# A change to a kernel

A Trainium2 kernel in raw Bass. Each change is traced through the code before it is run; then its result is given, and at the end why.

## The inputs

From the reference program:

~~~python
D_MODEL = 1024
BATCH = 1
SEQ = 256
DEPTH = 2
DEC_BATCH = 8
DEC_SEQ = 16
PAST_LEN = 256
CHUNK = 64
N_A = DEPTH // 2
N_B = DEPTH - N_A
GMLP_BLOCK = 128
D_GATE = 2 * D_MODEL
N_SG = 8
SG_W = D_GATE // N_SG
N_HEADS = 8
NOPE_DIM = 64
ROPE_DIM = 32
V_DIM = 64
Q_RANK = 384
KV_RANK = 256
ROPE_THETA = 10000.0
Q_BLOCK = 128
SCALE = (NOPE_DIM + ROPE_DIM) ** -0.5
N_EGROUPS = 4
EXPERTS_PER_GROUP = 4
N_EXPERTS = N_EGROUPS * EXPERTS_PER_GROUP
TOP_K = 2
D_EXPERT = 512
EPS = 1e-6
NEG = -1e30
kernel_name = 'yoco_gmlp_mla_hmoe_stream_step'
~~~

The reference program's inputs, by name, type and shape:

~~~text
x_prompt: float32 [1, 256, 1024]
x_sample: float32 [8, 16, 1024]
cache_ckv: float32 [8, 256, 256]
cache_krope: float32 [8, 256, 32]
norm_mix: float32 [2, 1024]
norm_ffn: float32 [2, 1024]
gm_w_in: float32 [1, 1024, 4096]
gm_b_in: float32 [1, 4096]
gm_ln_g: float32 [1, 2048]
gm_ln_b: float32 [1, 2048]
gm_w_s: float32 [1, 8, 128, 128]
gm_b_s: float32 [1, 8, 128]
gm_w_out: float32 [1, 2048, 1024]
gm_b_out: float32 [1, 1024]
kv_norm: float32 [1024]
w_dkv: float32 [1024, 288]
kv_a_norm: float32 [256]
k_rope_norm: float32 [32]
w_uk: float32 [256, 8, 64]
w_uv: float32 [256, 8, 64]
k_nope_norm: float32 [64]
w_dq: float32 [1, 1024, 384]
q_a_norm: float32 [1, 384]
w_uq: float32 [1, 384, 8, 96]
q_nope_norm: float32 [1, 64]
q_rope_norm: float32 [1, 32]
w_o: float32 [1, 512, 1024]
moe_w_group: float32 [2, 1024, 4]
moe_b_group: float32 [2, 4]
moe_w_expert: float32 [2, 1024, 16]
moe_b_expert: float32 [2, 16]
moe_w1: float32 [2, 16, 1024, 512]
moe_w3: float32 [2, 16, 1024, 512]
moe_w2: float32 [2, 16, 512, 1024]
~~~

## The kernel

This version passes the check below. Parts that the changes do not touch are left out, as marked.

~~~python
from contextlib import ExitStack
import numpy as np
import concourse.bass as bass
from concourse import mybir
ALU = mybir.AluOpType
ACT = mybir.ActivationFunctionType
AX = mybir.AxisListType
F32 = mybir.dt.float32
F32R = mybir.dt.float32r
I32 = mybir.dt.int32
U32 = mybir.dt.uint32
P = 128
TILES = 3
SAMPLE = 2
TOK = TILES * P
# ... lines 16 to 21 left out
SEQ, DECB, DECS, PAST = 256, 8, 16, 256
# ... lines 23 to 40 left out
SENT = NE - KEPT
# ... lines 42 to 79 left out
def build(nc, A, O):
    top = ExitStack()
    with top:
# ... lines 83 to 100 left out
        ps = top.enter_context(nc.psum_tensor("ps", [P, 8, 512], F32))
# ... lines 102 to 183 left out
        v_mean, v_square, v_ready, h_mixed = map(sem, ["v_mean", "v_square", "v_ready", "h_mixed"])
# ... lines 185 to 261 left out
        def gm_vector(v):
# ... lines 263 to 312 left out
            for t in range(TILES):
# ... lines 314 to 317 left out
                nc.vector.tensor_tensor(h[:, t].rearrange("p (c n) -> p c n", c=2), h[:, t].rearrange("p (c n) -> p c n", c=2),
                                        ps[:, 2 * t:2 * t + 2], ALU.add).then_inc(h_mixed, 1)
                weigh_rows(v, 0, t)
# ... lines 321 to 598 left out
        both = sb("rt_both", [P, 2, TILES, NE], F32, moe)
# ... lines 600 to 607 left out
        hot = sb("rt_hot", [P, 2, TILES, CAP], F32, moe)
        ov = sb("rt_over", [P, 4, NE], F32, moe)
        ovb = sb("rt_over_block", [P, EXTRA, NE], F32, moe)
        ovb2 = sb("rt_over_block2", [P, EXTRA, NE], F32, moe)
        ovt = sb("rt_over_table", [P, 2 * EXTRA + 1], F32, moe)
        ovt_i = sb("rt_over_table_i", [P, 2 * EXTRA + 1], I32, moe)
        kept_hot = sb("rt_kept_hot", [CAP, KEPT, TOK], F32R, moe)
        near = tmp[:, :, 0:KEPT]
        kept = sb("rt_kept", [P, 2, TILES, KEPT], F32, moe)
        kept_w = sb("rt_kept_weight", [P, TILES, KEPT], F32, moe)
        kept_gate = sb("rt_kept_gate", [CAP, KEPT], F32, moe)
        sent_w = sb("rt_sent_weight", [P, 2, TILES], F32, moe)
        back_i = sb("rt_back_i", [P, 2 * TILES], U32, moe)
        moe.close()
        xT_rows = [rows[:, 3], spare[:, 0], rows[:, 3]]
        y_rows = [[rows[:, i] for i in range(4)] + [spare[:, i] for i in range(2)],
                  [raw[:, 0, i * D:(i + 1) * D] for i in range(4)] + [rows[:, i] for i in range(2)]]
        kept_y = low3[0:CAPS[1], 0:2 * D].rearrange("q (e x n) -> q e x n", e=1, x=2)
        SPREAD = [(0, 1), (2, 3), (4, 7)]
        BX, BA, BB, BH, BY, BR = 0, 2, 3, 4, 5, 7
        ROW_BANK = [[0, 2, 4], [2, 4, 0]]
        pad_written = sem("pad_written")
        rt_xn, rt_xT, rt_xTc, rt_logits = sem("rt_xn"), sem("rt_xT"), sem("rt_xTc"), sem("rt_logits")
        rt_exp, rt_picked, rt_rank = sem("rt_expd"), sem("rt_pickd"), sem("rt_rankd")
        rt_hot = sem("rt_hotd")
        rt_dst, rt_table, scattered = sem("rt_dstd"), sem("rt_table"), sem("scattered")
        x_loaded = [sem("x_loaded0"), sem("x_loaded1")]
        xT_done, xh_ready, xl_ready = sem("xT_done"), sem("xh_ready"), sem("xl_ready")
        silu_done, hid_done = sem("silu_done"), sem("hid_done")
        halves = sem("halves_copied")
        hT_done, hh_ready, hl_ready = sem("hT_done"), sem("hh_ready"), sem("hl_ready")
        y_out, y_stored, y_final = sem("y_out"), sem("y_stored"), sem("y_final")
        y_back, combined = [sem(f"y_back{t}") for t in range(TILES)], sem("combined")
        kept_T, kept_low, spread = sem("kept_T"), sem("kept_low"), sem("spread")
        over = [{k: sem(f"over{l}_{k}") for k in ("w", "x", "pe", "act", "hid", "st")} for l in range(2)]
        def at_least(eng, s, n):
            if not isinstance(n, int) or n > 0:
                eng.wait_ge(s, n)
        SLOT = [[2, 3, 4, 5, 0, 1], [0, 3, 4, 5, 1, 2]]
        RAW_BASE = [N_IN // 2 + N_OUT // 2] * 2 + [1] + [0] * 3
        def raw_count(l, slot, q):
            return RAW_BASE[slot] + NE // 2 * l + q + 1
        def w_in_expert(l, name, e):
            w = A[name][l, bass.ds(e, 1)]
            return w.rearrange("o (k p) n -> p (o k) n" if name == "moe_w2" else "o (p k) n -> p (o k) n", p=P)
        def moe_w_view(w, nk):
            return w.rearrange("p (k n) -> p k n", k=nk)
        def moe_sync(sp, l):
            m0, E0, S = M_MOE[l], NE * l, SLOT[l]
            def load(name, e, j, slot):
                if not (isinstance(j, int) and j < 6):
                    sp.wait_ge(w_used, m0 + j - 5)
                sp.dma_start(moe_w_view(w_raw[slot], KE if name == "moe_w2" else KD),
                             w_in_expert(l, name, e)).then_inc(raw_loaded[slot], 16)
            if l == 0:
                sp.wait_ge(utl_ready, PAIRS)
                load("moe_w1", 0, 0, S[0])
                load("moe_w3", 0, 1, S[1])
                sp.wait_ge(stored, V_STORED)
                load("moe_w1", 1, 2, S[2])
                load("moe_w3", 1, 3, S[3])
                sp.wait_ge(w_used, m0 - 1)
                load("moe_w2", 0, 4, S[4])
                sp.wait_ge(w_used, m0)
                load("moe_w1", 2, 5, S[5])
            else:
                sp.wait_ge(at_qTc, TILES)
                load("moe_w1", 0, 0, S[0])
                sp.wait_ge(sm_o, 1)
                load("moe_w3", 0, 1, S[1])
# ... lines 678 to 684 stand in the diff
                    load("moe_w1", e, 3 * e - 1, S[2 if par else 5])
                load("moe_w3", e, 3 * e, S[3 if par else 0])
                load("moe_w2", e - 1, 3 * e + 1, S[4 if par else 1])
            for e in range(2, 5):
                of_expert(e, e % 2)
            with sp.Fori(0, (NE - 6) // 2) as i:
                of_expert(2 * i + 5, 1)
                of_expert(2 * i + 6, 0)
            of_expert(NE - 1, 1)
            load("moe_w2", NE - 1, 3 * NE - 1, S[5])
            if l == 0:
                load_keys_up(sp)
            s, cap = over[l], CAPS[l]
            sp.wait_ge(rt_table, l + 1)
            n_over = sp.value_load(ovt_i[0:1, 2 * EXTRA:2 * EXTRA + 1], min_val=0, max_val=EXTRA)
            sp.sem_inc(s["st"], 16)
            with sp.If(n_over > 0):
                with sp.Fori(0, EXTRA) as i:
                    e = sp.value_load(ovt_i[0:1, bass.ds(i, 1)], min_val=0, max_val=NE - 1)
                    row = sp.value_load(ovt_i[0:1, bass.ds(i + EXTRA, 1)], min_val=0, max_val=SLOTS)
                    sp.wait_ge(y_stored, 16 * (E0 + SENT if l else NE))
                    sp.wait_ge(w_used, m0 + 3 * NE)
                    if l:
                        sp.wait_ge(spread, TILES)
                    at_least(sp, s["st"], 16 * i + 16)
                    sp.dma_start(rows[0:cap, 0, :], xrows[bass.ds(row, cap), :]).then_inc(s["x"], 16)
                    for slot, name in enumerate(("moe_w1", "moe_w3", "moe_w2")):
                        sp.dma_start(moe_w_view(raw[:, slot, :], KE if slot == 2 else KD),
                                     w_in_expert(l, name, e)).then_inc(s["w"], 16)
                    at_least(sp, s["act"], 5 * i + 5)
                    sp.dma_start(yrows[bass.ds(row, cap), :], rows[0:cap, 2, :]).then_inc(s["st"], 16)
                sp.wait_ge(s["st"], 16 * EXTRA + 16)
            if l == 0:
                load_row_weights(sp)
            sp.wait_ge(y_stored, 16 * (E0 + SENT if l else NE))
            sp.sem_inc(y_final, 1)
        def experts(eng, step, after=None):
            for e in range(5):
                step(e, e % 2, e // 2)
                if after and e in after:
                    after[e]()
            with eng.Fori(0, (NE - 6) // 2) as i:
                step(2 * i + 5, 1, i + 2)
                step(2 * i + 6, 0, i + 3)
            step(NE - 1, 1, NE // 2 - 1)
        def is_first(e):
            return isinstance(e, int) and e == 0
        def is_second(e):
            return isinstance(e, int) and e == 1
        def is_last(e):
            return isinstance(e, int) and e == NE - 1
        def moe_pool(g, l):
            cap = CAPS[l]
            if l == 0:
                g.dma_start(xrows[SLOTS:ROWS], A["x_prompt"][0, 0:CAP, :]).then_inc(pad_written, 16)
                g.wait_ge(gm_xn, 2 * TILES)
            g.dma_start(gain[:], A["norm_ffn"][l:l + 1, :].partition_broadcast(P)).then_inc(ld_gain, 16)
            g.wait_ge(rt_dst, l + 1)
            for t in range(TILES):
                for k in range(2):
                    g.indirect_dma_start(xrows[0:SLOTS], bass.IndirectOffsetOnAxis(ap=dst_i[:, TILES * k + t:TILES * k + t + 1], axis=0),
                                         rows[:, t], None).then_inc(scattered, 16)
            g.wait_ge(scattered, 16 * 2 * TILES * (l + 1))
            g.wait_ge(pad_written, 16)
            def load_x(e, par):
                row = g.value_load(first_i[0:1, bass.ds(e, 1)], min_val=0, max_val=SLOTS)
                g.wait_ge(xT_done, NE * l + (2 if isinstance(e, int) and e == 2 else e - 1))
                g.dma_start(rows[0:cap, par, :], xrows[bass.ds(row, cap), :]).then_inc(x_loaded[par], 16)
            for e in range(2, 4):
                load_x(e, e % 2)
# ... lines 755 to 786 left out
        def weigh_rows(v, l, t):
            if t == 0:
                v.wait_ge(ld_gain, 32 + 16 * l)
            v.wait_ge(h_mixed, TILES * l + t + 1)
            nc.vector.tensor_tensor(rows[:, t].rearrange("q (k p) -> q k p", k=KD), by_slice(h[:, t], KD), by_slice(gain[:], KD),
                                    ALU.mult).then_inc(rt_xn, 1)
# ... lines 793 to 883 left out
        def route_scalar(a, l):
            def square(t):
                a.wait_ge(h_mixed, TILES * l + t + 1)
# ... lines 887 to 953 left out
        def x_banks(cap, bank=BX):
            return ps[:, bank:bank + 2, 0:4 * CAP].rearrange("p b (k t) -> p b k t", t=CAP)[:, :, :, 0:cap]
        def h_bank(cap, bank=BH):
# ... lines 957 to 1074 left out
        def moe_vector(v, l):
# ... lines 1076 to 1129 left out
            def keep_rows():
                v.wait_ge(xT_done, E0 + 2)
                own, shape = spot[:, :, SENT:NE], [P, TILES, cap]
                for i in range(KEPT):
                    dve_link(v, nc.vector.tensor_tensor(hot[:, i, :, 0:cap], const[:, C_SLOT:C_SLOT + cap].unsqueeze(1).to_broadcast(shape),
                                                        own[:, :, i].unsqueeze(2).to_broadcast(shape), ALU.is_equal))
                dve_link(v, nc.vector.tensor_scalar(near, own, float(cap), None, ALU.is_le))
# ... lines 1137 to 1338 left out
        UNITS = [(0, 0, HEADS), (1, 0, HEADS // 2), (1, HEADS // 2, HEADS)]
        cTs = sb("at_cache_cT", [P, DECB, 2, KC], F32, at)
        krT = sb("at_krT", [QK, DECB + 1, KC], F32, at)
        psT = sb("at_psT", [P, 2, 4 * P], F32, at)
        new_rinv = sb("at_new_rinv", [P, P], F32, at)
        cTn = sb("at_cTn", [P, 2, P], F32, at)
        cqT = sb("at_cqT", [P, 3, P], F32, at)
        cst = sb("at_cache", [P, 2 * DECB, KVR + ROPE], F32, at)
        w_uk = sb("at_w_uk", [P, 2, HEADS * NOPE], F32, at)
        rinv = sb("at_rinv", [P, DECB, KC], F32, at)
        qa = sb("at_qa", [P, 2, DECB, HEADS * DECS], F32, at)
        sqT = qa[:].rearrange("p s b n -> p s (b n)")
        pcT = sb("at_pcT", [P, 2, HEADS, DECB, DECS], F32, at)
        wukT = pcT[0:QK].rearrange("p s h b q -> p (s h b q)").rearrange("p (h n) -> p h n", h=HEADS)
        gain2 = sb("at_gain", [P, D], F32, at)
        work = sb("at_work", [P, 4, D], F32, at)
        oT = sb("at_oT", [P, 4, TOK], F32, at)
        c_sb = sb("at_c", [P, TILES, KVR + ROPE], F32, at)
        q_sb = sb("at_q", [P, TILES, HEADS, QK], F32, at)
        kr = sb("at_krope", [P, TILES, ROPE], F32, at)
        rot = raw[:, 0, WCOL - 2 * 24 * 16:].rearrange("p (i n c) -> p i n c", i=2, c=ROPE // 2)
        g_kva, g_kr = sb("at_g_kva", [P, KVR], F32, at), sb("at_g_kr", [P, ROPE], F32, at)
        g_qr = sb("at_g_qr", [P, ROPE], F32, at)
        key_ms = gain2[:, 0:DECB * 2 * HEADS].rearrange("p (b n) -> p b n", b=DECB)
        g_qk = sb("at_g_qk", [QK, 3], F32, at)
        ast = sb("at_stat", [P, 64], F32, at)
        qT = sb("at_qT", [QK, 2, HEADS, P], F32, at)
        qTs = gain2[0:QK].rearrange("p (b n) -> p b n", b=DECB)
        turns = sb("at_turns", [P, 4, TILES, ROPE // 2], F32, at)
        kst = sb("at_kstat", [P, 3, HEADS], F32, at)
        kcat = sb("at_kcat", [P, 2, HEADS, QK], F32, at)
        cq_sb = kcat[:].rearrange("p a h n -> p (a h n)")[:, 0:TILES * QR].rearrange("p (t n) -> p t n", t=TILES)
        kTp = raw[0:QK, 1, 0:HEADS * SEQ].rearrange("p (h k) -> p h k", h=HEADS)
        vp = raw[:, 1, HEADS * SEQ:HEADS * SEQ + 2 * HEADS * VD].rearrange("p (t n) -> p t n", t=2)
        q_words = q_sb[:].rearrange("p t h n -> p (t h n)")
        s_sb = q_words[:, 0:DECB * KALL].rearrange("p (b k) -> p b k", b=DECB)
        sst = sb("at_sample_stat", [P, DECB, 3], F32, at)
        rmax = sb("at_rmax", [P, HEADS], F32, at)
        rsum = sb("at_rsum", [P, HEADS], F32, at)
        at.close()
        p_sb, pT = work[:, 0], work[:, 1]
        c_own = work[:, 2:4].rearrange("k a n -> k (a n)").rearrange("k (b r) -> k b r", b=DECB)
        w_dkv = raw[:, 0, 0:KD * (KVR + ROPE)].rearrange("p (k n) -> p k n", k=KD)
        w_dq = raw[:, 2, 0:KD * QR].rearrange("p (k n) -> p k n", k=KD)
        w_uv = raw[:, 1, KD * QR:].rearrange("p (k n) -> p k n", k=2)
        w_uq01 = raw[:, 1, 0:2 * HEADS * QK].rearrange("p (k n) -> p k n", k=2)
        w_uq2 = raw[:, 2, KD * QR:KD * QR + HEADS * QK]
        free0 = KD * (KVR + ROPE)
        cT = raw[:, 0, free0:free0 + 512].rearrange("p (a s t) -> p a s t", a=2, s=2)
        sq = raw[:, 0, free0 + 512:free0 + 1024]
        spread_ms = [psT[:].rearrange("p a n -> p (a n)"), sqT[:, 0]]
        w_o = raw[:, 2, :].rearrange("p (k n) -> p k n", k=4)
        ld_uq, ld_uv = sem("ld_uq"), sem("ld_uv")
        ld_atg, ld_wo = sem("ld_atg"), sem("ld_wo")
        ld_cache = [sem("ld_cache0"), sem("ld_cache1")]
        ch_T, ch_c, ch_K, ch_sq, ch_red, ch_norm = map(sem, ["ch_T", "ch_cd", "ch_K", "ch_sqd", "ch_redd", "ch_normd"])
        ch_spread, ch_turned, ch_rinv = map(sem, ["ch_spreadd", "ch_turned", "ch_rinvd"])
        w_scaled, row_inv, nw_copy = map(sem, ["w_scaledd", "row_invd", "nw_copy"])
        ld_uk = sem("ld_uk")
        qa_done, qa_copied = sem("qa_done"), sem("qa_copied")
        sm_s, sm_max, sm_exp, sm_p, sm_pT, sm_pTc, sm_pc, sm_pcc = map(
            sem, ["sm_s", "sm_maxd", "sm_expd", "sm_p", "sm_pT", "sm_pTc", "sm_pc", "sm_pcc"])
        sm_new, ld_own, own_zeroed = sem("sm_new"), sem("ld_own"), sem("own_zeroed")
        sm_o, pads_zeroed = sem("sm_o"), sem("pads_zeroed")
        at_xT, at_xc, at_proj, at_projc = map(sem, ["at_xTd", "at_xc", "at_proj", "at_projc"])
        at_lat, at_cqT, at_cqTc, at_qd, at_qc = map(
            sem, ["at_lat", "at_cqTd", "at_cqTc", "at_qd", "at_qc"])
        at_qn, at_qT, at_qTc = sem("at_qn"), sem("at_qTd"), sem("at_qTc")
        at_T, at_cTc, at_kv, at_sq, at_red, at_rt = map(sem, ["at_T", "at_cTc", "at_kv", "at_sqd", "at_red", "at_rt"])
        at_v, at_kcat, at_KT, at_kT = sem("at_v"), sem("at_kcatd"), sem("at_KT"), sem("at_kTd")
# ... lines 1409 to 1414 stand in the diff
            n = slice(8 * half, 8 * half + 8)
            sp.dma_start(cst[:, n, 0:KVR], A["cache_ckv"].rearrange("b (t p) r -> p (b t) r", p=P)[:, n]
                         ).then_inc(ld_cache[half], 16)
            sp.dma_start(cst[:, n, KVR:], A["cache_krope"].rearrange("b (t p) r -> p (b t) r", p=P)[:, n]
                         ).then_inc(ld_cache[half], 16)
        def load_keys_up(sp):
            sp.wait_ge(w_used, M_MOE[0] + 3 * NE - 3)
            sp.dma_start(w_uk[:], A["w_uk"].rearrange("(k p) h n -> p k (h n)", p=P)).then_inc(ld_uk, 16)
            load_cached(sp, 0)
            load_cached(sp, 1)
        def load_row_weights(sp):
            sp.wait_ge(w_used, M_MOE[0] + 3 * NE - 5)
            sp.dma_start(w_dq, A["w_dq"][0].rearrange("(p k) n -> p k n", p=P)).then_inc(ld_rows, 16)
            sp.wait_ge(w_used, M_MOE[0] + 3 * NE - 1)
            sp.dma_start(w_dkv, A["w_dkv"].rearrange("(p k) n -> p k n", p=P)).then_inc(ld_rows, 16)
            sp.wait_ge(w_used, M_MOE[0] + 3 * NE)
            up = A["w_uq"][0].rearrange("(p k) h n -> p k (h n)", p=P)
            sp.dma_start(w_uq01, up[:, 0:2]).then_inc(ld_uq, 16)
            sp.dma_start(w_uq2, up[:, 2]).then_inc(ld_uq, 16)
        def at_sync(sp):
            sp.dma_start(w_uv, A["w_uv"].rearrange("(k p) h n -> p k (h n)", p=P)).then_inc(ld_uv, 16)
            sp.wait_ge(at_qd, TILES)
            sp.dma_start(w_o, A["w_o"][0].rearrange("(k p) n -> p k n", p=P)).then_inc(ld_wo, 16)
        def at_pool(g):
            g.wait_ge(combined, TILES)
            g.dma_start(g_kva[:], A["kv_a_norm"].rearrange("(a n) -> a n", a=1).partition_broadcast(P)).then_inc(ld_atg, 16)
            g.dma_start(g_kr[:], A["k_rope_norm"].rearrange("(a n) -> a n", a=1).partition_broadcast(P)).then_inc(ld_atg, 16)
            g.dma_start(g_qr[:], A["q_rope_norm"].partition_broadcast(P)).then_inc(ld_atg, 16)
            g.dma_start(g_qk[0:NOPE, 0:1], A["q_nope_norm"][0].rearrange("(n a) -> n a", a=1),
                        allow_slow_non_contiguous=True).then_inc(ld_atg, 16)
            g.dma_start(g_qk[0:NOPE, 1:2], A["k_nope_norm"].rearrange("(n a) -> n a", a=1),
                        allow_slow_non_contiguous=True).then_inc(ld_atg, 16)
            g.wait_ge(at_lat, 2 * TILES + 1)
            for b in range(DECB):
                g.dma_start(c_own[P - DECS:P, b], c_sb[b * DECS:(b + 1) * DECS, SAMPLE, 0:KVR]).then_inc(ld_own, 16)
            nc.gpsimd.memset(c_own[0:P - DECS], 0.0).then_inc(own_zeroed, 1)
            for t in range(2):
                g.dma_start(O[2][0, t * P:(t + 1) * P, :], c_sb[:, t, 0:KVR]).then_inc(stored, 16)
                g.dma_start(O[3][0, t * P:(t + 1) * P, :], kr[:, t, :]).then_inc(stored, 16)
            g.dma_start(O[4].rearrange("b s r -> (b s) r"), c_sb[:, SAMPLE, 0:KVR]).then_inc(stored, 16)
            g.dma_start(O[5].rearrange("b s r -> (b s) r"), kr[:, SAMPLE, :]).then_inc(stored, 16)
        def rotate(v, x, out, c1, s1, c2, s2, shape):
            half = ROPE // 2
            x1, x2 = x[..., 0:half], x[..., half:ROPE]
            n = 1
            for w in shape[1:-1]:
                n *= w
            r = [rot[:, i, 0:n] if len(shape) == 3 else rot[:, i, 0:n].rearrange("p (t h) c -> p t h c", h=HEADS)
                 for i in range(2)]
            dve_link(v, nc.vector.tensor_tensor(r[0], x1, s1, ALU.mult))
            dve_link(v, nc.vector.tensor_tensor(r[1], x2, s2, ALU.mult))
            dve_link(v, nc.vector.tensor_tensor(out[..., 0:half], x1, c1, ALU.mult))
            dve_link(v, nc.vector.tensor_tensor(out[..., half:ROPE], x2, c2, ALU.mult))
            dve_link(v, nc.vector.tensor_tensor(out[..., 0:half], out[..., 0:half], r[1], ALU.subtract))
            return nc.vector.tensor_tensor(out[..., half:ROPE], out[..., half:ROPE], r[0], ALU.add)
        def at_vector(v):
            v.wait_ge(ld_rows, 32)
            nc.vector.tensor_tensor(w_dq, w_dq, g_in[:, KD:2 * KD].unsqueeze(2).to_broadcast([P, KD, QR]), ALU.mult
                                    ).then_inc(w_scaled, 1)
            nc.vector.tensor_tensor(w_dkv, w_dkv, g_in[:, 0:KD].unsqueeze(2).to_broadcast([P, KD, KVR + ROPE]), ALU.mult
                                    ).then_inc(w_scaled, 1)
            nc.vector.memset(krT[0:NOPE], 0.0).then_inc(pads_zeroed, 1)
            nc.vector.memset(wukT[NOPE:QK], 0.0).then_inc(pads_zeroed, 1)
            key_squares(v, 0)
            key_squares(v, 1)
            for t in range(TILES):
                combine_rows(v, 0, t, wts, combined)
                v.wait_ge(combined, t + 1)
                if t:
                    key_squares(v, t + 1)
                mean_square(v, work[:, 0], h[:, t], stat[:, 0, t:t + 1])
            nc.vector.tensor_scalar(stat[:, 1, 0:TILES], stat[:, 0, 0:TILES], 1.0, EPS, ALU.mult, ALU.add).then_inc(ms_ready, 1)
            roots["rms"] += 1
            v.wait_ge(rms_ready, roots["rms"])
            nc.vector.reciprocal(stat[:, 1, 0:TILES], stat[:, 1, 0:TILES]).then_inc(row_inv, 1)
            key_means(v, 0)
            v.wait_ge(ld_uq, 32)
            nc.vector.tensor_tensor(w_uq01, w_uq01, g_in[:, 2 * KD:2 * KD + 2].unsqueeze(2).to_broadcast([P, 2, HEADS * QK]),
                                    ALU.mult).then_inc(w_scaled, 1)
            nc.vector.tensor_scalar(w_uq2, w_uq2, g_in[:, 2 * KD + 2:2 * KD + 3], None, ALU.mult).then_inc(w_scaled, 1)
            v.wait_ge(ld_atg, 80)
            dve_link(v, nc.vector.memset(g_qk[NOPE:QK, :], 1.0))
            dve_link(v, nc.vector.tensor_tensor(g_qk[0:NOPE, 2:3], g_qk[0:NOPE, 0:1], g_qk[0:NOPE, 1:2], ALU.mult))
            cos3 = const[:, C_COS:C_COS + 48].rearrange("p (t c) -> p t c", t=TILES)
            sin3 = const[:, C_SIN:C_SIN + 48].rearrange("p (t c) -> p t c", t=TILES)
            for i, (turn, a) in enumerate(((cos3, 0), (sin3, 0), (cos3, 16), (sin3, 16))):
                dve_link(v, nc.vector.tensor_tensor(turns[:, i], turn, g_qr[:, a:a + 16].unsqueeze(1).to_broadcast([P, TILES, 16]),
                                                    ALU.mult))
            key_inverses(v, 0)
            for t in range(TILES):
                latent_rows(v, t, cos3, sin3)
            query_rows(v, 0)
            key_squares(v, 4)
            query_rows(v, 1)
            key_squares(v, 5)
            query_rows(v, 2)
            key_squares(v, 6)
            key_squares(v, 7)
            key_means(v, 1)
            key_inverses(v, 1)
            for n in range(TILES):
                key_rows(v, n)
            unit_scores(v, 0)
            v.wait_ge(sm_new, 1)
            v.wait_ge(ch_rinv, 3)
            s_new = s_sb[:, :, KC:]
            new = ps[:, 5, 0:2 * P].rearrange("p (a b k) -> p a b k", a=2, b=DECB)
            dve_link(v, nc.vector.tensor_tensor(s_new, new[:, 0], new_rinv[:].rearrange("p (b k) -> p b k", b=DECB), ALU.mult))
            dve_link(v, nc.vector.tensor_tensor(s_new, s_new, new[:, 1], ALU.add))
            scores(v, 0)
            unit_softmax(v, 0)
            for b in range(DECB):
                if b + 1 < DECB:
                    scores(v, b + 1)
# ... lines 1529 to 1534 stand in the diff
                    unit_softmax(v, b // 4 + 1)
                if b in (0, 4):
                    unit_out(v, b // 4)
            unit_out(v, 2)
            v.wait_ge(sm_o, 1)
            o3 = ps[:, 0:2].rearrange("p b (h x q) -> p (b h) x q", h=2, x=2)
            nc.vector.tensor_copy(oT[0:VD, :, SEQ:], o3[0:VD, :, 0]).then_inc(at_o, 1)
            nc.vector.tensor_copy(oT[VD:P, :, SEQ:], o3[VD:P, :, 1]).then_inc(at_o, 1)
            moe_split_l(v, 1, 0, 0, 0)
# ... lines 1544 to 1551 stand in the diff
        def latent_rows(v, t, cos3, sin3):
            v.wait_ge(at_projc, 2 * t + 2)
            st = ast[:, 3 * t:3 * t + 3]
            c, r = c_sb[:, t, 0:KVR], c_sb[:, t, KVR:]
            mean_square(v, work[:, 0, 0:KVR], c, st[:, 0:1])
            mean_square(v, work[:, 0, 0:ROPE], r, st[:, 1:2])
            mean_square(v, work[:, 0, 0:QR], cq_sb[:, t], st[:, 2:3])
            nc.vector.tensor_scalar(st, st, 1.0, EPS, ALU.mult, ALU.add).then_inc(ms_ready, 1)
            roots["rms"] += 1
            v.wait_ge(rms_ready, roots["rms"])
            nc.vector.reciprocal(st, st).then_inc(row_inv, 1)
            v.wait_ge(row_inv, t + 2)
            nc.vector.scalar_tensor_tensor(c, c, st[:, 0:1], g_kva[:], ALU.mult, ALU.mult).then_inc(at_lat, 1)
            dve_link(v, nc.vector.scalar_tensor_tensor(r, r, st[:, 1:2], g_kr[:], ALU.mult, ALU.mult))
            one = slice(t, t + 1)
            rotate(v, c_sb[:, one, KVR:], kr[:, one], cos3[:, one], sin3[:, one], cos3[:, one], sin3[:, one], [P, 1, 16]
                   ).then_inc(at_lat, 1)
            if t == SAMPLE:
                v.wait_ge(at_lat, 2 * TILES)
                nc.vector.tensor_copy(c_sb[:, SAMPLE, KVR:], kr[:, SAMPLE]).then_inc(at_lat, 1)
        def query_rows(v, t):
            v.wait_ge(at_qc, t + 1)
            q = q_sb[:, t]
            j = work[:, 0, 0:HEADS * QK].rearrange("p (h n) -> p h n", h=HEADS)
            a0 = 9 + 2 * HEADS * t
            nope, rope = ast[:, a0:a0 + HEADS], ast[:, a0 + HEADS:a0 + 2 * HEADS]
            dve_link(v, nc.vector.tensor_tensor(j, q, q, ALU.mult))
            dve_link(v, nc.vector.tensor_reduce(rope, j[:, :, NOPE:QK], AX.X, ALU.add))
            dve_link(v, nc.vector.tensor_reduce(nope, j[:, :, 0:NOPE], AX.X, ALU.add))
            dve_link(v, nc.vector.tensor_scalar(rope, rope, float(NOPE // ROPE), None, ALU.mult))
            both = ast[:, a0:a0 + 2 * HEADS]
            rms_inverse(v, both, both, 1.0 / NOPE)
            dve_link(v, nc.vector.tensor_tensor(q[:, :, NOPE:QK], q[:, :, NOPE:QK],
                                                rope.unsqueeze(2).to_broadcast([P, HEADS, ROPE]), ALU.mult))
            nc.vector.tensor_tensor(q[:, :, 0:NOPE], q[:, :, 0:NOPE], nope.unsqueeze(2).to_broadcast([P, HEADS, NOPE]), ALU.mult
                                    ).then_inc(at_qn, 1)
            shape = [P, HEADS, 16]
            c1, s1, c2, s2 = (turns[:, i, t].unsqueeze(1).to_broadcast(shape) for i in range(4))
            rotate(v, q[:, :, NOPE:QK], q[:, :, NOPE:QK], c1, s1, c2, s2, shape).then_inc(at_qn, 1)
        def key_squares(v, b):
            v.wait_ge(ch_sq, 2 * b + 2)
            nc.vector.tensor_reduce(key_ms[:, b], sqT[:, b % 2].rearrange("p (h d) -> p h d", d=NOPE), AX.X, ALU.add
                                    ).then_inc(ch_red, 1)
        def key_means(v, half):
            v.wait_ge(ch_red, 4 * half + 4)
            x = key_ms[:, 4 * half:4 * half + 4]
            nc.vector.tensor_scalar(x, x, 1.0 / NOPE, EPS, ALU.mult, ALU.add).then_inc(ch_norm, 1)
        def key_inverses(v, half):
            v.wait_ge(ch_norm, 3 * half + 2)
            x = key_ms[:, 4 * half:4 * half + 4]
            nc.vector.reciprocal(x, x).then_inc(ch_norm, 1)
        def scores(v, b):
            v.wait_ge(sm_s, b + 1)
            x = s_sb[:, b, 0:KC]
            dve_link(v, nc.vector.tensor_tensor(x, ps[:, b % 2, 0:KC], rinv[:, b], ALU.mult))
            dve_link(v, nc.vector.tensor_tensor(x, x, ps[:, b % 2, KC:2 * KC], ALU.add))
            dve_link(v, nc.vector.tensor_reduce(sst[:, b, 0:1], s_sb[:, b], AX.X, ALU.max))
            nc.vector.tensor_scalar(sst[:, b, 1:2], sst[:, b, 0:1], -SCALE, None, ALU.mult).then_inc(sm_max, 1)
        def key_rows(v, n):
            k3 = ps[:, K_BANK[n]].rearrange("p (h d) -> p h d", h=HEADS)
            v.wait_ge(at_sq, n + 1)
            nc.vector.tensor_reduce(kst[:, n], sq[:].rearrange("p (h d) -> p h d", h=HEADS), AX.X, ALU.add
                                    ).then_inc(at_red, 1)
            v.wait_ge(at_red, 2 * n + 1)
            nc.vector.tensor_scalar(kst[:, n], kst[:, n], 1.0 / NOPE, EPS, ALU.mult, ALU.add).then_inc(at_red, 1)
            v.wait_ge(at_rt, 2 * n + 1)
            nc.vector.reciprocal(kst[:, n], kst[:, n]).then_inc(at_rt, 1)
            if n == SAMPLE:
                return
            nc.vector.tensor_copy(kcat[:, n, :, NOPE:], kr[:, n].unsqueeze(1).to_broadcast([P, HEADS, ROPE])
# ... lines 1622 to 1629 left out
        def unit_scores(v, u):
# ... lines 1631 to 1641 left out
            own = slice(t * P, (t + 1) * P)
            nc.vector.scalar_tensor_tensor(x[:, :, own], s3[:, :, own], SCALE,
# ... lines 1644 to 1655 left out
        def unit_out(v, u):
# ... lines 1657 to 1661 left out
            nc.vector.tensor_copy(oT[0:VD, pair, t * P:(t + 1) * P], o3[0:VD, :, 0]).then_inc(at_o, 1)
            nc.vector.tensor_copy(oT[VD:P, pair, t * P:(t + 1) * P], o3[VD:P, :, 1]).then_inc(at_o, 1)
        def at_scalar(a):
# ... lines 1665 to 1784 left out
            def sample_latent(b):
                a.wait_ge(sm_pc, b + 1)
                nc.scalar.activation(pcT[:, :, :, b, :], ps[:, 4 + b % 2, 0:2 * P].rearrange("p (s h q) -> p s h q", s=2, h=HEADS),
                                     ACT.Copy).then_inc(sm_pcc, 1)
            for s in range(2):
                a.wait_ge(qa_done, s + 1)
                nc.scalar.activation(qa[:, s].rearrange("p b (h q) -> p h b q", h=HEADS),
                                     ps[:, 2 * s:2 * s + 2].rearrange("p c (h b q) -> p (c h) b q", h=4, b=DECB),
                                     ACT.Copy).then_inc(qa_copied, 1)
# ... lines 1794 to 1860 left out
        def at_tensor(pe):
# ... lines 1862 to 2005 left out
            key_products(5)
            query_products(2)
            key_products(6)
            for n in range(TILES):
                turn_latent(n)
            key_products(7)
            keys_and_values(0)
            keys_and_values(1)
            own_keys()
            turn_inverses(0)
            turn_keys(0)
            turn_keys(1)
            turn_inverses(1)
            pe.wait_ge(ch_spread, 3)
            pe.wait_ge(nw_copy, 2)
            nc.tensor.transpose(ps[:, 1, 0:P], new_rinv[:], ident).then_inc(ch_turned, 1)
            pe.wait_ge(at_qn, 2 * TILES)
            pe.wait_ge(at_kcat, 4)
            for i, t in enumerate(Q_ORDER):
                pe.wait_ge(*((ch_rinv, 3) if i == 0 else (ch_rinv, 2) if i == 1 else (at_kT, NEW)))
                for hh in range(HEADS):
                    last = nc.tensor.transpose(ps[0:QK, 2 * i + hh // 4, (hh % 4) * P:(hh % 4 + 1) * P], q_sb[:, t, hh], ident)
                last.then_inc(at_qT, 1)
            def sample_scores(b):
                if b >= 2:
                    pe.wait_ge(sm_max, b - 1)
                for s in range(2):
                    nc.tensor.matmul(ps[:, b % 2, 0:KC], qa[:, s, b], cTs[:, b, s], start=s == 0, stop=s == 1)
                nc.tensor.matmul(ps[:, b % 2, KC:2 * KC], qTs[:, b], krT[:, b], start=True, stop=True).then_inc(sm_s, 1)
            def new_scores():
                for b in range(DECB):
                    own = slice(b * DECS, (b + 1) * DECS)
                    for s in range(2):
                        nc.tensor.matmul(ps[:, 5, own], qa[:, s, b], cTn[:, s, own], start=s == 0, stop=s == 1)
                    last = nc.tensor.matmul(ps[:, 5, P + b * DECS:P + (b + 1) * DECS], qTs[:, b], krT[:, DECB, own],
                                            start=True, stop=True)
                last.then_inc(sm_new, 1)
            def latent_queries():
                for s in range(2):
                    pe.wait_ge(at_qTc, s + 1)
                    for hh in range(HEADS):
                        last = nc.tensor.matmul(ps[:, 2 * s + hh // 4, (hh % 4) * P:(hh % 4 + 1) * P],
                                                wukT[:, hh, s * P:(s + 1) * P], qTs[:, :, hh * DECS:(hh + 1) * DECS],
                                                start=True, stop=True)
                    last.then_inc(qa_done, 1)
            def unit_products(u):
                t, h0, h1 = UNITS[u]
                n = (t + 1) * P
                if u:
                    pe.wait_ge(at_o, 2 * u)
                for i, hh in enumerate(range(h0, h1)):
                    last = nc.tensor.matmul(ps[:, 6 + i * n // 512, i * n % 512:i * n % 512 + n], qT[:, t, hh], kTp[:, hh, 0:n],
                                            start=True, stop=True)
                last.then_inc(at_sc, 1)
            def unit_turn(u):
                t, h0, h1 = UNITS[u]
                x = unit_view(u, p_sb)
                pe.wait_ge(at_p2, u + 1)
                i = 0
                for c in range(t + 1):
                    for hh in range(h1 - h0):
                        last = nc.tensor.transpose(ps[:, 6 + i // 4, (i % 4) * P:(i % 4 + 1) * P], x[:, hh, c * P:(c + 1) * P], ident)
                        i += 1
                last.then_inc(at_PTx, 1)
            def unit_values(u):
                t, h0, h1 = UNITS[u]
                pe.wait_ge(at_PTc, u + 1)
                for i in range((h1 - h0) // 2):
                    hp = h0 // 2 + i
                    for c in range(t + 1):
# ... lines 2076 to 2081 stand in the diff
            unit_products(0)
            pe.wait_ge(at_qTc, TILES)
            pe.wait_ge(qa_copied, 2)
            new_scores()
            sample_scores(0)
            sample_scores(1)
            unit_turn(0)
            pe.wait_ge(ld_own, 16 * DECB)
            pe.wait_ge(own_zeroed, 1)
            for b in range(DECB):
                if b >= 2:
                    pe.wait_ge(sm_pTc, b - 1)
                pe.wait_ge(sm_p, b + 1)
                for c in range(2):
                    nc.tensor.transpose(ps[:, 2 + b % 2, c * P:(c + 1) * P], s_sb[:, b, c * P:(c + 1) * P], ident)
                nc.tensor.transpose(ps[:, 2 + b % 2, KC:KC + P], s_sb[:, b, KALL - P:KALL], ident).then_inc(sm_pT, 1)
                if b in (3, 7):
                    unit_turn(b // 4 + 1)
                if b in (0, 4):
                    unit_values(b // 4)
                if b + 2 < DECB:
# ... lines 2103 to 2108 stand in the diff
                        rows_ = c_own[:, b] if c == 2 else cst[:, 2 * b + c]
                        probs = psT[:, b % 2, c * P:(c + 1) * P]
                        last = nc.tensor.matmul(ps[:, 4 + b % 2, s * P:(s + 1) * P], rows_[:, s * P:(s + 1) * P], probs,
                                                start=c == 0, stop=c == 2)
# ... lines 2113 to 2118 stand in the diff
                for s in range(2):
                    last = nc.tensor.matmul(ps[:, hh // 4, (hh % 4) * P:(hh % 4 + 1) * P],
                                            w_uv[:, s, (hh // 2) * P:(hh // 2 + 1) * P],
# ... lines 2122 to 2128 stand in the diff
                        last = nc.tensor.matmul(ps[:, O_BANK[t] + c], oT[:, k, t * P:(t + 1) * P],
                                                w_o[:, k, c * 512:c * 512 + 512], start=k == 0, stop=k == 3)
                last.then_inc(at_y, 1)
        out_stored = sem("out_stored")
        block = top.enter_context(nc.Block())
        @block.sync
        def _(sp):
            gm_sync(sp)
            moe_sync(sp, 0)
            at_sync(sp)
            moe_sync(sp, 1)
            for t in range(TILES):
                sp.wait_ge(combined, TILES + t + 1)
                out = O[0][0, t * P:(t + 1) * P, :] if t < SAMPLE else O[1].rearrange("b s d -> (b s) d")
                sp.dma_start(out, h[:, t]).then_inc(out_stored, 16)
            sp.wait_ge(out_stored, 16 * TILES)
            sp.wait_ge(stored, LAT_STORED)
        @block.gpsimd
        def _(g):
            gm_pool(g)
            moe_pool(g, 0)
            at_pool(g)
            moe_pool(g, 1)
        @block.scalar
        def _(a):
            gm_scalar(a)
            route_scalar(a, 0)
            moe_scalar(a, 0)
            at_scalar(a)
            route_scalar(a, 1)
            moe_scalar(a, 1)
        @block.vector
        def _(v):
            gm_vector(v)
            route_vector(v, 0)
            moe_vector(v, 0)
            at_vector(v)
            route_vector(v, 1)
            moe_vector(v, 1)
        @block.tensor
        def _(pe):
            gm_tensor(pe)
            route_tensor(pe, 0)
            moe_tensor(pe, 0)
            at_tensor(pe)
            route_tensor(pe, 1)
            moe_tensor(pe, 1)
_INS = ['x_prompt', 'x_sample', 'cache_ckv', 'cache_krope', 'norm_mix', 'norm_ffn', 'gm_w_in', 'gm_b_in', 'gm_ln_g',
        'gm_ln_b', 'gm_w_s', 'gm_b_s', 'gm_w_out', 'gm_b_out', 'kv_norm', 'w_dkv', 'kv_a_norm', 'k_rope_norm', 'w_uk',
        'w_uv', 'k_nope_norm', 'w_dq', 'q_a_norm', 'w_uq', 'q_nope_norm', 'q_rope_norm', 'w_o', 'moe_w_group',
        'moe_b_group', 'moe_w_expert', 'moe_b_expert', 'moe_w1', 'moe_w3', 'moe_w2']
_OUTS = [((1, SEQ, D), 'float32'), ((DECB, DECS, D), 'float32'), ((1, SEQ, KVR), 'float32'),
         ((1, SEQ, ROPE), 'float32'), ((DECB, DECS, KVR), 'float32'), ((DECB, DECS, ROPE), 'float32'),
         ((1, DECB, DECS, DG), 'float32')]
def kernel(**inputs):
    import numpy as _np
    import concourse.bacc as _bacc
    from concourse import mybir as _mybir
    from concourse.bass_utils import run_bass_kernel_spmd as _run
    nc = _bacc.Bacc("TRN2", target_bir_lowering=False, num_devices=1)
    arrays, ins, outs = {}, {}, []
    for name in _INS:
        a = _np.ascontiguousarray(inputs[name])
        arrays[f"in_{name}_dram"] = a
        ins[name] = nc.dram_tensor(f"in_{name}_dram", a.shape, _mybir.dt.from_np(a.dtype), kind="ExternalInput").ap()
    arrays["in_const_dram"] = constants()
    ins["const"] = nc.dram_tensor("in_const_dram", (P, CONST_W), _mybir.dt.float32, kind="ExternalInput").ap()
    for i, (shape, dtype) in enumerate(_OUTS):
        dt = _mybir.dt.from_np(_np.dtype(dtype))
        outs.append(nc.dram_tensor(f"out_{i}_dram", shape, dt, kind="ExternalOutput").ap())
# ... lines 2199 to 2201 left out
~~~

## The check

Each version is built for the chip and then run in the instruction-level simulator with its race detector on. The run must end, and the outputs must be finite and agree with the reference within bounds. A version can fail by a data race, a semaphore race, a deadlock, NaN or inf, wrong values, a read of memory that it has not written, or a refusal by the build. The simulator fills memory that was never written with NaN and refuses most reads of bytes that still belong to an earlier tile. The race detector takes semaphore waits and drains, with what follows from them, as order. Queue order serves between TensorE's matmuls and transposes, except in the row-tile case below; on another engine it does not order a compute instruction's write after an earlier compute instruction's read, whatever the distance. It also counts as data races, when nothing orders them, two engines on one PSUM bank and 32-partition quadrant, reads included; two matmuls from different row tiles of one tiling mode into one bank and quadrant; and two Pool instructions in which different Q7 cores both read or both write the same 16 partitions, the cores being counted from each operand's start partition. A wait on an engine's compute instruction covers its earlier compute instructions. Most reads of SBUF or PSUM bytes last written under another tensor's name are refused, padding included.

## Change 1, to the kernel above

~~~diff
--- before.py
+++ after.py
@@ -678,7 +678,7 @@
                 load("moe_w1", 1, 2, S[2])
                 load("moe_w3", 1, 3, S[3])
                 load("moe_w2", 0, 4, S[4])
-                sp.wait_ge(at_y, TILES)
+                sp.wait_ge(at_y, 4 + TILES - 1)
                 load("moe_w1", 2, 5, S[5])
             def of_expert(e, par):
                 if not (isinstance(e, int) and e == 2):
@@ -1409,6 +1409,10 @@
         at_sc, at_p1, at_e, at_p2, at_PTc, at_pv, at_o = map(
             sem, ["at_sc", "at_p1", "at_e", "at_p2", "at_PTc", "at_pv", "at_o"])
         at_y = sem("at_y")
+        y_added = qa_copied
+        OUT_AT = (1, 2, 3, 5)
+        def out_part(c):
+            return ps[:, 4 + (OUT_AT[c] + 1) % 2, 256:512]
         NEW, K_BANK = 2, [2, 0, 3]
         O_BANK, Q_ORDER = ROW_BANK[1], [SAMPLE, 0, 1]
         def load_cached(sp, half):
@@ -1529,6 +1533,11 @@
                 v.wait_ge(sm_exp, b + 1)
                 dve_link(v, nc.vector.reciprocal(sst[:, b, 2:3], sst[:, b, 2:3]))
                 nc.vector.tensor_scalar(s_sb[:, b], s_sb[:, b], sst[:, b, 2:3], None, ALU.mult).then_inc(sm_p, 1)
+                if b - 1 in OUT_AT:
+                    c = OUT_AT.index(b - 1)
+                    v.wait_ge(at_y, c + 1)
+                    own = h[:, 0, c * 256:c * 256 + 256]
+                    nc.vector.tensor_tensor(own, own, out_part(c), ALU.add).then_inc(y_added, 1)
                 if b in (1, 5):
                     unit_scores(v, b // 4 + 1)
                 if b in (2, 6):
@@ -1544,8 +1553,11 @@
             moe_split_l(v, 1, 1, 1, 1)
             v.wait_ge(stored, LAT_STORED)
             dve_link(v, nc.vector.memset(picked[:, TILES].bitcast(F32), 0.0))
-            for t in range(TILES):
-                v.wait_ge(at_y, t + 1)
+            v.wait_ge(y_added, 6)
+            v.sem_inc(h_mixed, 1)
+            weigh_rows(v, 1, 0)
+            for t in range(1, TILES):
+                v.wait_ge(at_y, 4 + t)
                 nc.vector.tensor_tensor(h[:, t].rearrange("p (c n) -> p c n", c=2), h[:, t].rearrange("p (c n) -> p c n", c=2),
                                         ps[:, O_BANK[t]:O_BANK[t] + 2], ALU.add).then_inc(h_mixed, 1)
                 weigh_rows(v, 1, t)
@@ -2076,6 +2088,14 @@
                         last = nc.tensor.matmul(ps[:, 6 + i // 2, (i % 2) * 256:(i % 2) * 256 + 256], vp[:, c, hp * P:(hp + 1) * P],
                                                 pT[:, c * 512 + i * 256:c * 512 + i * 256 + 256], start=c == 0, stop=c == t)
                 last.then_inc(at_pv, 1)
+            def first_rows_out(c):
+                if c == 0:
+                    pe.wait_ge(at_o, 2)
+                    pe.wait_ge(ld_wo, 16)
+                pe.wait_ge(sm_pcc, OUT_AT[c])
+                for k in range(4):
+                    last = nc.tensor.matmul(out_part(c), oT[:, k, 0:P], w_o[:, k, c * 256:c * 256 + 256], start=k == 0, stop=k == 3)
+                last.then_inc(at_y, 1)
             pe.wait_ge(pads_zeroed, 2)
             latent_queries()
             pe.wait_ge(ch_rinv, 1)
@@ -2103,6 +2123,8 @@
                     sample_scores(b + 2)
                 if b >= 2:
                     pe.wait_ge(sm_pcc, b - 1)
+                if b - 1 in OUT_AT:
+                    pe.wait_ge(y_added, 2 + OUT_AT.index(b - 1) + 1)
                 pe.wait_ge(sm_pTc, b + 1)
                 for s in range(2):
                     for c in range(3):
@@ -2113,6 +2135,8 @@
                 last.then_inc(sm_pc, 1)
                 if b in (0, 4):
                     unit_products(b // 4 + 1)
+                if b in OUT_AT:
+                    first_rows_out(OUT_AT.index(b))
             unit_values(2)
             pe.wait_ge(sm_pcc, DECB)
             for hh in range(HEADS):
@@ -2122,7 +2146,7 @@
                                             pcT[:, s, hh].rearrange("p b q -> p (b q)"), start=s == 0, stop=s == 1)
             last.then_inc(sm_o, 1)
             pe.wait_ge(ld_wo, 16)
-            for t in range(TILES):
+            for t in range(1, TILES):
                 pe.wait_ge(at_o, [2, 6, 8][t])
                 for c in range(2):
                     for k in range(4):
~~~

### Trace

**Step 1. The diff in order.**
- `moe_sync(1)`: the SP wait before loading `S[5]` (raw slot 2) becomes `at_y >= 6`.
- New names: `y_added = qa_copied` (one semaphore, two names), `OUT_AT = (1, 2, 3, 5)`, and `out_part(c)`, columns 256:512 of PSUM bank 4 or 5.
- `at_vector`, sample loop: four adds of `out_part(c)` into `h[:, 0]`, each incrementing `y_added`.
- `at_vector`, tail: tile 0's add becomes `wait y_added 6`, `v.sem_inc(h_mixed, 1)`, `weigh_rows(v, 1, 0)`. Tiles 1 and 2 wait for `at_y` 5 and 6.
- `at_tensor`: `first_rows_out(c)`, a `y_added` wait before the value matmuls, a call at the end of b = 1, 2, 3, 5, and a final loop over tiles 1 and 2.

**Step 2. Count of `at_y`.** Four calls give 1..4, then t = 1 gives 5 and t = 2 gives 6. Vector waits c+1 (1..4), then 4+t (5, 6). SP waits 4+3-1 = 6, which is every `w_o` read, so the load over raw slot 2 stays behind them. All increments come from PE, in program order. The counts agree.

**Step 3. Can the shared semaphore be met by the wrong increment?** ACT raises `qa_copied` to 2. PE runs `pe.wait_ge(qa_copied, 2)` before `new_scores()`, hence before any `at_y`. Vector's first increment follows `v.wait_ge(at_y, 1)`. Both ACT increments and that PE wait therefore come before Vector's 3. PE then waits 2+index+1: 3 at b=2, 4 at b=3, 5 at b=4, 6 at b=6, each one Vector increment later. The printed waits are unambiguous. Other waits on `qa_copied`, if any, are in left-out lines.

**Step 4. Bank assignment.** `4 + (OUT_AT[c] + 1) % 2` gives:
- c=0, b=1: bank 4, last read by `sample_latent(0)`; PE waits `sm_pcc` 1.
- c=1, b=2: bank 5, reader `sample_latent(1)`; waits 2.
- c=2, b=3: bank 4, reader `sample_latent(2)`; waits 3.
- c=3, b=5: bank 4, reader `sample_latent(4)`; waits 5.

Each wait covers exactly the ACT read of that bank. The next value matmul into the same bank is at b = 2, 3, 4, 6, each preceded by the matching `y_added` wait, so PE cannot write while Vector reads. ACT's next read of the bank needs `sm_pc` of that later trip, also after the Vector read. Meanwhile ACT may read the other bank, which is no conflict. `new_scores` used bank 5 columns 0:256, and Vector consumed it before `scores(v, 0)`.

**Step 5. Accumulation bits.** Each 256-column group runs k = 0..3 with `start=k == 0` and nothing between. Its start clears the whole bank's bits over the written quadrants, but the half-bank latent group is closed and already copied. The next trip's start clears them again after the add. The Trainium skill's PSUM page says that only bits are cleared, not data, so no closed sum is lost.

**Step 6. Operands of the early product.** `oT[:, k, 0:P]` for all four k needs every pair of prompt tile 0. `UNITS[0] = (0, 0, HEADS)` writes all pairs in `unit_out(0)`, whose two increments give `at_o` 2, and c=0 waits for that. Is `w_o` present? `ld_wo` 16 is waited at c=0. SP issues that load after `at_qd` 3, which does not depend on the sample loop. Four slices of 256 cover D = 1024. Each add has one PSUM input and one SBUF input on Vector, with a float32 result in SBUF, so it is legal.

**Step 7. Cycle search, first trips.** PE b=1 issues `sample_scores(3)` before its tail. Tail c=0 needs `at_o` 2, already waited by `unit_products(1)` at b=0, plus `sm_pcc` 1. Vector trip 2 runs `scores(3)` (`sm_s` 4 is given), `sm_p` 3, then waits `at_y` 1. PE b=2 needs `sm_p` 3, issued before the add, then `y_added` 3. No loop.

**Step 8. Middle and last trips.** Vector trip 3 needs `sm_s` 5 from PE b=2, issued ahead of that trip's `y_added` wait. At b=3, `unit_turn(1)` needs `at_p2` 2 from `unit_softmax(1)` in Vector trip 2, after an add already released. At b=4, Vector waits `at_y` 3 from the end of PE b=3, and `unit_out(1)` follows. PE calls `unit_values(1)` before its `y_added` 5 wait, and `unit_products(2)` gets `at_o` 4. At b=6, `at_y` 4 comes from the end of b=5 and `scores(7)` from `sample_scores(7)` at b=5. b=7 has no new wait. No cycle between PE and Vector.

**Step 9. The earlier `sm_pcc` wait against ACT.** PE now needs `sample_latent(b-1)` at the end of b, where it formerly needed it only after the next trip's transposes. If ACT copies `psT` for b+1 before that latent copy, there is a deadlock. If it copies `psT` for b and then the latent of b-1, there is none. An ACT exp as far ahead as b+2 is harmless, since `scores(b+2)` precedes the add in Vector trip b+1. ACT's loop is left out, so this stays an open risk without evidence of a fault.

**Step 10. Is `v.sem_inc(h_mixed, 1)` too early?** It is not a completion signal by itself: the PSUM page warns that a sequencer increment can fire while an engine instruction is in flight. Here `v.wait_ge(y_added, 6)` stands first, and all four increments ride on the adds, so the adds have finished. Vector work after the fourth add is followed by the linked memset of `picked`. `dve_link`'s body is not printed, but its use before dependent instructions implies a wait. `h_mixed` goes 3, 4, 5, 6, as the consumers expect.

**Step 11. What the removed `at_y` 1 wait used to order.** Vector already waits `sm_o` 1, which covers all earlier PE work, the early products included. PE reads outstanding after it are `oT` for tiles 1 and 2 and `w_o`, which were also outstanding before when `rows[:, 0]` was written. Writing `h[:, 0]` inside the sample loop is behind the PE transposes of h through `at_y`. The mean-square read of h by Vector finished through the `ms_ready`/`rms_ready` round trip.

**Step 12. Final banks.** `O_BANK = [2, 4, 0]`. Tile 1 writes banks 4 and 5 after `sm_pcc` 8 and `y_added` 6. Tile 2 writes banks 0 and 1 after `at_o` 8, which covers Vector's `o3` copies. Banks 2 and 3 no longer carry tile 0; their last ACT reads are covered by `sm_pTc` 8 at b=7.

**Step 13. Weighing.** No fault follows from the printed lines. The riskiest new access is Vector's read of `out_part(c)` in a bank that PE and ACT share. It is closed by `pe.wait_ge(sm_pcc, OUT_AT[c])` on one side and `pe.wait_ge(y_added, 2 + OUT_AT.index(b - 1) + 1)` on the other. The remaining risks are the unseen ACT order (deadlock) and unseen uses of `qa_copied`. The forecast is a pass.

Verdict before the run: it passes the check (chance of passing: 80 in 100).

### Result

The version passed the check. It also gave the right result on a Trainium2 chip.

## Why change 1 passed

A near version failed with a data race:

~~~text
PsumBankConflict: PSUM bank conflict (core 0): PE WRITE(ps) and the earlier Activation READ(ps) both use PSUM bank 4, partitions 0-31, and nothing orders them: the earlier instruction is Activation instruction #296 and engine PE is only synchronized with Activation instructions through #295.
Prior Instruction I-1560 : ACT Activation wait:S[sm_pc]>=1 out=[dt.float32@at_pcT_set:[[2048, 128], [128, 16], [1, 16]]] in=[dt.float32@ps_set+2048:[[4096, 128], [1, 256]], 0, 1, 0] func=ActivationFunctionType.Copy  update:S[sm_pcc]++1
[cut]
~~~

From that version to this one:

~~~diff
--- before.py
+++ after.py
@@ -1413,5 +1413,5 @@
         OUT_AT = (1, 2, 3, 5)
         def out_part(c):
-            return ps[:, 4 + c % 2, 256:512]
+            return ps[:, 4 + (OUT_AT[c] + 1) % 2, 256:512]
         NEW, K_BANK = 2, [2, 0, 3]
         O_BANK, Q_ORDER = ROW_BANK[1], [SAMPLE, 0, 1]
@@ -1534,4 +1534,9 @@
                 dve_link(v, nc.vector.reciprocal(sst[:, b, 2:3], sst[:, b, 2:3]))
                 nc.vector.tensor_scalar(s_sb[:, b], s_sb[:, b], sst[:, b, 2:3], None, ALU.mult).then_inc(sm_p, 1)
+                if b - 1 in OUT_AT:
+                    c = OUT_AT.index(b - 1)
+                    v.wait_ge(at_y, c + 1)
+                    own = h[:, 0, c * 256:c * 256 + 256]
+                    nc.vector.tensor_tensor(own, own, out_part(c), ALU.add).then_inc(y_added, 1)
                 if b in (1, 5):
                     unit_scores(v, b // 4 + 1)
@@ -1540,11 +1545,4 @@
                 if b in (0, 4):
                     unit_out(v, b // 4)
-                if b - 1 in OUT_AT:
-                    c = OUT_AT.index(b - 1)
-                    v.wait_ge(at_y, c + 1)
-                    if c == 0:
-                        v.wait_ge(qa_copied, 2)
-                    own = h[:, 0, c * 256:c * 256 + 256]
-                    nc.vector.tensor_tensor(own, own, out_part(c), ALU.add).then_inc(y_added, 1)
             unit_out(v, 2)
             v.wait_ge(sm_o, 1)
@@ -2095,6 +2093,5 @@
                     pe.wait_ge(at_o, 2)
                     pe.wait_ge(ld_wo, 16)
-                if c >= 2:
-                    pe.wait_ge(y_added, c + 1)
+                pe.wait_ge(sm_pcc, OUT_AT[c])
                 for k in range(4):
                     last = nc.tensor.matmul(out_part(c), oT[:, k, 0:P], w_o[:, k, c * 256:c * 256 + 256], start=k == 0, stop=k == 3)
@@ -2127,4 +2124,6 @@
                 if b >= 2:
                     pe.wait_ge(sm_pcc, b - 1)
+                if b - 1 in OUT_AT:
+                    pe.wait_ge(y_added, 2 + OUT_AT.index(b - 1) + 1)
                 pe.wait_ge(sm_pTc, b + 1)
                 for s in range(2):
~~~

The easiest place to break is the end of trip `b`, where PE writes `out_part(c)` into a bank that Activation may still be reading. The latent sum of trip `b` uses bank `4 + b % 2`. `(OUT_AT[c] + 1) % 2` picks the other bank: 4, 5, 4, 4 for b = 1, 2, 3, 5. Its last Activation reader is `sample_latent(b - 1)`, which raises `sm_pcc` to `b`, exactly what `pe.wait_ge(sm_pcc, OUT_AT[c])` requires.

The near version lacked that wait. Its message names a PE write and the Activation copy that waits `sm_pc>=1`, reads bank 4 and feeds `pcT`: `sample_latent(0)`. The PE write is likely the c = 0 product at b = 1, since `4 + c % 2` also gives bank 4 there. PE was synchronized only through #295, and the copy is #296. The matmul used columns 256:512 and the copy 0:256, but the message and the skill's PSUM page both judge by bank and quadrant.

At c = 3 the near formula gave bank 5, the bank of trip 5's own latent, which `sm_pcc` 5 would not cover; the new formula gives 4 (not run separately). The added `pe.wait_ge(y_added, 2 + OUT_AT.index(b - 1) + 1)` keeps PE's next latent sum off the bank until Vector's add has read it.

The trace in hindsight. The decision was reached in step 4, which paired each output bank with its last Activation reader and each `sm_pcc` value; steps 7 and 8 closed the cycle search. Step 9 rested on Activation's left-out loop; the pass shows that order does not deadlock. The near message, with PE synchronized through #295 and `sample_latent(0)` at #296, likely reflects the `psT` copy of trip 1 coming first, the harmless order the step described. Step 3 left other uses of `qa_copied` open, and the race detector found none harmful. Step 10 guessed that `dve_link` implies a wait; its body is not printed, though the increment itself rests on `v.wait_ge(y_added, 6)`.

To carry over. When a matmul result is placed in the unused half of a PSUM bank that another engine reads in a pipelined loop, compute for every trip which read last touched that bank and quadrant, and match the semaphore value waited for to that read, whatever the columns.
